# A change to a kernel

A Trainium2 kernel in Tile. Each change is traced through the code before it is run; then its result is given, and at the end why.

## The inputs

From the reference program:

~~~python
D_MODEL = 2048
BATCH = 1
SEQ = 1024
DEPTH = 1
D_MIX = D_MODEL
CONV_K = 4
S5_WIDTH = D_MIX // 4
S5_GROUP = 16
S5_NGROUPS = S5_WIDTH // S5_GROUP
S5_STATE = 64
S5_DT_MIN = 1e-3
S5_DT_MAX = 1e-1
ML_HEADS = 4
ML_DV = 192
ML_DQK = ML_DV // 2
ML_WIDTH = ML_HEADS * ML_DV
ML_QK_DIM = ML_HEADS * ML_DQK
ML_CHUNK = 64
SSD_WIDTH = D_MIX - S5_WIDTH - ML_WIDTH
SSD_HEADDIM = 64
SSD_HEADS = SSD_WIDTH // SSD_HEADDIM
SSD_GROUPS = 4
SSD_RATIO = SSD_HEADS // SSD_GROUPS
SSD_STATE = 128
SSD_CHUNK = 128
SSD_CONV_DIM = SSD_WIDTH + 2 * SSD_GROUPS * SSD_STATE
SSD_DT_MIN = 1e-3
SSD_DT_MAX = 1e-1
IN_SIZES = (S5_WIDTH, S5_WIDTH,
            2 * ML_QK_DIM, ML_WIDTH,
            ML_HEADS, ML_HEADS, ML_WIDTH,
            ML_WIDTH,
            SSD_CONV_DIM, SSD_HEADS, SSD_WIDTH)
N_IN = sum(IN_SIZES)
DEEPNORM_ALPHA = (2.0 * DEPTH) ** 0.25
DEEPNORM_BETA = (8.0 * DEPTH) ** -0.25
EPS = 1e-5
kernel_name = 'hybrid_s5_mlstm_ssd_parallel_heads'
~~~

The reference program's inputs, by name, type and shape:

~~~text
x: float32 [1, 1024, 2048]
w_in: float32 [1, 2048, 6676]
w_out: float32 [1, 2048, 2048]
ln_g: float32 [1, 2048]
ln_b: float32 [1, 2048]
s5_lambda_re: float32 [1, 32, 64]
s5_lambda_im: float32 [1, 32, 64]
s5_log_step: float32 [1, 32]
s5_b_re: float32 [1, 32, 64, 16]
s5_b_im: float32 [1, 32, 64, 16]
s5_c_re: float32 [1, 32, 16, 64]
s5_c_im: float32 [1, 32, 16, 64]
s5_d: float32 [1, 512]
s5_w_glu: float32 [1, 512, 512]
s5_b_glu: float32 [1, 512]
ml_conv_w: float32 [1, 4, 768]
ml_conv_b: float32 [1, 768]
ml_i_bias: float32 [1, 4]
ml_f_bias: float32 [1, 4]
ml_norm_g: float32 [1, 768]
ssd_conv_w: float32 [1, 4, 1792]
ssd_conv_b: float32 [1, 1792]
ssd_dt_bias: float32 [1, 12]
ssd_a_log: float32 [1, 12]
ssd_d: float32 [1, 12]
ssd_norm_g: float32 [1, 768]
~~~

## The kernel

This version passes the check below. Parts that the changes do not touch are left out, as marked.

~~~python
from contextlib import ExitStack, nullcontext
import concourse.bass as bass
import concourse.tile as tile
from concourse import mybir
from concourse.masks import make_identity
from concourse._compat import with_exitstack
F32 = mybir.dt.float32
F32R = mybir.dt.float32r
BF16 = mybir.dt.bfloat16
I32 = mybir.dt.int32
AF = mybir.ActivationFunctionType
ALU = mybir.AluOpType
PSUM = bass.MemoryType.PSUM
DRAM = bass.MemoryType.DRAM
P = 128
L = 1024
D = 2048
HT = 512
NK = 16
EPS = 1e-5
ALPHA = 2.0 ** 0.25
# ... lines 22 to 28 stand in the diff
    _COLS[_k] = (NCOL, _w)
    NCOL += _w
@with_exitstack
def hybrid_trunk(ctx: ExitStack, tc: tile.TileContext, a: dict, out: bass.AP, dbg=None):
    nc = tc.nc
    pe, act, dve, pool, sync = nc.tensor, nc.scalar, nc.vector, nc.gpsimd, nc.sync
    cp = ctx.enter_context(tc.tile_pool(name="cp", bufs=1))
# ... lines 36 to 43 stand in the diff
    if dbg is not None:
        mixT = dbg
    else:
        mixT = dr.tile([D, L], F32, name="mixT", tag="mixT")
    def gt(name, shape=(P, HT), dtype=F32):
        return gp.tile(list(shape), dtype, name=name, tag="g")
    def pm(name):
        return mx.tile([P, HT], F32, name=name, tag="mx")
    ident = cp.tile([P, P], F32, name="ident")
    make_identity(nc, ident)
    tri = cp.tile([P, P], F32, name="tri")
# ... lines 55 to 66 left out
    cols = cp.tile([P, NCOL], F32, name="cols")
    def col(nm, shape=None):
# ... lines 69 to 73 left out
    cw_s, cb_s = col("ssd_conv_w", 14), col("ssd_conv_b")
    cw_q, cb_q = col("ml_conv_w", 6), col("ml_conv_b")
    d_col, sg_col, mg_col = col("ssd_d"), col("ssd_norm_g"), col("ml_norm_g")
    bglu = col("s5_b_glu")
    def late_constants():
        sync.dma_start(out=cols, in_=a["cols"])
        sync.dma_start(out=gbias, in_=a["gate_bias"].partition_broadcast(P))
        sync.dma_start(out=nega, in_=a["ssd_a_log"].partition_broadcast(P))
        yield
        act.activation(out=nega, in_=nega, func=AF.Exp)
        dve.tensor_scalar_mul(nega, nega, -1.0)
        yield
    halo_s = cp.tile([P, 14, 3], F32, name="halo_s")
# ... lines 87 to 98 stand in the diff
        t = gt(nm, (np_, HT))
        sync.dma_start(out=t, in_=rowd[h][row].partition_broadcast(np_))
        return t
    s5d = {}
# ... lines 103 to 108 stand in the diff
        def __init__(self):
            self.q, self.acc = [], 0.0
        def add(self, gen, rate=1.0):
            self.q.append((gen, rate))
        def tick(self):
            if not self.q:
                return
            self.acc += self.q[0][1]
            while self.acc >= 1.0 and self.q:
# ... lines 118 to 123 stand in the diff
                    pass
            self.q, self.acc = [], 0.0
    bg = Background()
    warm = gt("warm", dtype=BF16)
    dve.memset(warm, 0.0)
    wps = mx.tile([P, HT], F32, name="warmp", tag="mx")
    for _ in range(NWARM):
        pe.matmul(wps, lhsT=warm[:, 0:P], rhs=warm, start=True, stop=True)
    def split(raw, th, tl):
        act.copy(out=th, in_=raw)
        dve.tensor_sub(out=tl, in0=raw, in1=th.bitcast(F32))
    class Tokens:
        def __init__(self, src, nm, early=False):
            self.src, self.nm, self.h, self.l, self.early = src, nm, [], [], early
        def load(self, kk):
            assert kk == len(self.h)
# ... lines 140 to 146 stand in the diff
            split(r, th, tl)
            self.h.append(th)
            self.l.append(tl)
        def load_early(self, kk):
            th = xp.tile([P, 2, HT], F32R, name=f"{self.nm}h{kk}", tag="xh")
            tl = xp.tile([P, 2, HT], F32R, name=f"{self.nm}l{kk}", tag="xl")
            if kk == 0:
                W.begin()
            for i in range(2):
                r = gt(f"{self.nm}r{kk}{i}")
                sync.dma_start(out=r, in_=self.src(kk)[:, i])
                split(r, th[:, i], tl[:, i])
                if kk == 0:
# ... lines 160 to 192 stand in the diff
            sync.dma_start(out=r[:, i], in_=src[:, i])
            split(r[:, i], th[:, i], tl[:, i])
        def next(self, ahead=True):
            if not self.ready:
                self.emit()
            t = self.ready.pop(0)
            if ahead and not self.ready and self.at < len(self.plan):
                self.emit()
            return t
    W = Weights()
    def plan_c(t):
        W.plan += [(a["w_c"][t, u], (P, 8, P)) for u in range(2)]
    def plan_t(src, N):
        W.plan += [(src[u], (P, 2, N)) for u in range(8)]
    def proj_c(X, nm):
        ps = pj.tile([P, HT], F32, name=nm + "p", tag="pj")
        for u in range(2):
            wh, wl = W.next()
            for k in range(8):
                K = u * 8 + k
                x_h, x_l = X.h[K // 2][:, K % 2, :], X.l[K // 2][:, K % 2, :]
                pe.matmul(ps, lhsT=wh[:, k, :], rhs=x_h, start=(K == 0), stop=False)
                pe.matmul(ps, lhsT=wh[:, k, :], rhs=x_l, start=False, stop=False)
                pe.matmul(ps, lhsT=wl[:, k, :], rhs=x_h, start=False, stop=(K == 15))
            if u == 0:
                bg.tick()
        return ps
    def proj_pair(X, N, nm, evac, toks, lead):
        ps = {t: pj.tile([P, HT], F32, name=f"{nm}p{t}", tag="pj") for t in toks}
        units = []
        for i in range(8 + lead):
            if i < 8:
                units.append(W.next())
            for t, u in ((toks[0], i), (toks[1], i - lead)):
                if not 0 <= u < 8:
                    continue
                wh, wl = units[u]
                for k in range(2):
                    s_h, s_l = X.h[u][:, k, t * P:(t + 1) * P], X.l[u][:, k, t * P:(t + 1) * P]
                    o = ps[t][:, :N]
                    K = 2 * u + k
# ... lines 234 to 240 left out
    def proj_t(X, N, nm, evac, toks=(0, 1, 2, 3), before=None, after=None):
        ps = {t: pj.tile([P, HT], F32, name=f"{nm}p{t}", tag="pj") for t in toks}
        for u in range(8):
            if before is not None:
                before(u)
            wh, wl = W.next()
            if u in (0, 7):
                order = [(t, k) for t in toks for k in range(2)]
            else:
                order = [(t, k) for k in range(2) for t in toks]
            for t, k in order:
                K = 2 * u + k
                s_h, s_l = X.h[u][:, k, t * P:(t + 1) * P], X.l[u][:, k, t * P:(t + 1) * P]
                o = ps[t][:, :N]
                pe.matmul(o, lhsT=s_h, rhs=wh[:, k, :], start=(K == 0), stop=False)
                pe.matmul(o, lhsT=s_h, rhs=wl[:, k, :], start=False, stop=False)
                pe.matmul(o, lhsT=s_l, rhs=wh[:, k, :], start=False, stop=(K == 15))
                if K == 15:
                    evac(t, ps[t])
            if after is not None:
                after(u)
            bg.tick()
    def conv(ps, halo, cw, cb, t, dest, nm):
        stg = sp.tile([P, 3 + HT], F32, name=nm + "st", tag="cst")
        act.copy(out=stg[:, 3:], in_=ps)
        pool.tensor_copy(out=stg[:, 0:3], in_=halo[:, t, :])
        pool.tensor_copy(out=halo[:, t, :], in_=stg[:, HT:HT + 3])
        c = gt(nm + "cv")
        dve.tensor_scalar(out=c, in0=stg[:, 0:HT], scalar1=cw[:, t, 0:1], scalar2=cb[:, t:t + 1], op0=ALU.mult, op1=ALU.add)
        for j in range(1, 4):
            dve.scalar_tensor_tensor(out=c, in0=stg[:, j:j + HT], scalar=cw[:, t, j:j + 1], in1=c, op0=ALU.mult, op1=ALU.add)
        act.activation(out=dest, in_=c, func=AF.Silu)
    def gates(h, G):
# ... lines 274 to 289 left out
        DT = sp.tile([P, 4, 12], F32, name=n + "DT", tag="DT")
        LC = gt(n + "LC", (P, 4, 68))
# ... lines 292 to 299 left out
        ps = pm(n + "cs")
        pe.matmul(ps[:, :144], lhsT=tri, rhs=LC[:, :, 0:36], start=True, stop=True)
        NC = sp.tile([P, 4, 36], F32, name=n + "NC", tag="NC")
# ... lines 303 to 307 left out
        act.copy(out=ac, in_=pr[0:12, :])
        sync.dma_start(out=rowd[h][0:12], in_=ac)
        b = gt(n + "b", (4, HT))
        act.copy(out=b, in_=pr[32:36, :])
        pt = pm(n + "t")
        for c in range(4):
            pe.transpose(pt[0:68, c * P:(c + 1) * P], LC[:, c, :], ident)
        lf = gt(n + "lf", (4, HT))
        act.copy(out=lf, in_=pt[32:36, :])
        ir = gt(n + "ir", (4, HT))
        act.copy(out=ir, in_=pt[64:68, :])
        return NC, b, lf, ir
    def ssd_super(h, sgp, tiles, DT, NC, ys):
        n = f"s{h}{sgp}"
        xs, BT, CT = tiles[0:3], tiles[3:5], tiles[5:7]
# ... lines 323 to 348 left out
        def fetch(k):
            pbs[k] = spread(h, 6 * sgp + k, n + f"A{k}")
# ... lines 351 to 372 left out
        def states(gg):
# ... lines 374 to 377 left out
            for c in range(4):
# ... lines 379 to 385 left out
                else:
                    for r in range(3):
                        sl = slice(64 * r, 64 * r + 64)
# ... lines 389 to 391 left out
        def ypair(t):
            y = pm(n + f"y{t}")
            ks = (2 * t, 2 * t + 1)
            for c in range(4):
                sl = slice(c * P, (c + 1) * P)
                for q, k in enumerate(ks):
                    pe.matmul(y[64 * q:64 * q + 64, sl], lhsT=dtx[:, c, k, :], rhs=Ms[k][:, sl], start=(c == 0), stop=False, skip_group_check=True)
            for c in range(4):
                sl = slice(c * P, (c + 1) * P)
# ... lines 401 to 440 left out
        yield
        yield
        ypair(1)
        yield
# ... lines 445 to 455 stand in the diff
        ps = pm(f"ms{h}")
        pe.matmul(ps, lhsT=ones, rhs=sm, start=True, stop=True)
        rs = gt(f"rs{h}")
        dve.tensor_scalar_add(rs, ps, EPS)
        act.activation(out=rs, in_=rs, func=AF.Sqrt)
        dve.reciprocal(rs, rs)
        yield
        for t in range(6):
            dve.scalar_tensor_tensor(out=yg[t], in0=yg[t], scalar=sg_col[:, t:t + 1], in1=rs, op0=ALU.mult, op1=ALU.mult)
            sync.dma_start(out=mixT[1280 + t * P:1280 + (t + 1) * P, h * HT:(h + 1) * HT], in_=yg[t])
            if t % 2:
                yield
    def ml_gates(h, G, NC, b, lf, ir, res):
# ... lines 469 to 482 left out
        Bj = sp.tile([P, 4, 4], F32, name=n + "Bj", tag="mBj")
        dve.tensor_tensor(out=Bj, in0=G[:, :, 16:20], in1=NC[:, :, 32:36], op=ALU.add)
        yield
        yield
        mt = pm(n + "mt")
        for c in range(4):
            pe.transpose(mt[:, 4 * c:4 * c + 4], m[:, c * P:(c + 1) * P], ident[0:4, 0:4])
        em = sp.tile([P, 16], F32, name=n + "em", tag="mem")
        act.activation(out=em, in_=mt[:, 0:16], func=AF.Exp, scale=-1.0)
        res += [Bj, em]
    def relay(dst, src, t):
        r = t * P
        while r < (t + 1) * P:
            hd = r // 96
# ... lines 497 to 504 stand in the diff
        Dm, qs, Pm, wk = [None] * 4, [None] * 4, [None] * 4, [None] * 4
        sprd = {}
        def fetch(hd):
            sprd[hd] = spread(h, 16 + hd, n + f"A2{hd}", 96), spread(h, 12 + hd, n + f"A{hd}")
        def scores(hd):
            E, Dm[hd] = sprd.pop(hd)
            act.activation(out=E, in_=E, func=AF.Exp)
            for c in range(4):
                sl = slice(c * P, (c + 1) * P)
                dve.scalar_tensor_tensor(out=Dm[hd][:, sl], in0=Dm[hd][:, sl], scalar=Bj[:, c, hd:hd + 1], in1=low, op0=ALU.add, op1=ALU.min)
# ... lines 515 to 518 left out
        def weigh(hd):
            pS = pm(n + f"S{hd}")
            for c in range(4):
                sl = slice(c * P, (c + 1) * P)
# ... lines 523 to 532 left out
        def chunk(c, hd):
            sl = slice(c * P, (c + 1) * P)
            v = vx[:, c, hd, :]
            po = pm(n + f"o{hd}{c}")
            first = h == 0 and c == 0
# ... lines 538 to 571 left out
        for c in range(4):
            for p in range(2):
                pool.tensor_copy(out=den[:, 4 * c + 2 * p:4 * c + 2 * p + 2], in_=hm[c][p][:, :, 192:193].rearrange("p a o -> p (a o)"))
        nd = sp.tile([P, 16], F32, name=n + "nd", tag="mnd")
        dve.scalar_tensor_tensor(out=nd, in0=den, scalar=-1.0, in1=den, op0=ALU.mult, op1=ALU.max)
        dve.tensor_tensor(out=nd, in0=nd, in1=em, op=ALU.max)
        dve.reciprocal(nd, nd)
        t1 = sp.tile([P, 16], F32, name=n + "t1", tag="mt1")
        dve.tensor_mul(out=t1, in0=nd, in1=nd)
        dve.tensor_mul(out=t1, in0=t1, in1=msq)
        dve.tensor_scalar(out=t1, in0=t1, scalar1=1.0 / 192.0, scalar2=EPS, op0=ALU.mult, op1=ALU.add)
        act.activation(out=t1, in_=t1, func=AF.Sqrt)
# ... lines 584 to 598 stand in the diff
            w = 1
            for x_ in shape[1:]:
                w *= x_
# ... lines 602 to 607 left out
            if len(shape) == 3:
                v = v.rearrange("p (x y) -> p x y", x=shape[1])
            return v.bitcast(dtype) if dtype != F32 else v
        mul, add, sub = ALU.mult, ALU.add, ALU.subtract
        MAGIC = 12582912.0
        def ts(o, i, s1, o1, s2=None, o2=None):
# ... lines 614 to 624 left out
        def exp_acc(x, p, wk):
            y, k, f, k1, e, i1 = wk
# ... lines 627 to 649 left out
        for t_, nm in ((b1, "s5_b1"), (b2, "s5_b2"), (c1, "s5_c1"), (c2, "s5_c2")):
# ... lines 651 to 661 left out
        x2, r2 = st((P, 2, 32)), st((P, 2, 32))
        tt(x2[:, 0, :], lre, step, mul)
        ts(x2[:, 1, :], x2[:, 0, :], 8.0, mul)
        exp_acc(x2, r2, [st((P, 2, 32)) for _ in range(5)] + [st((P, 2, 32), I32)])
        dve.tensor_copy(out=rho, in_=r2[:, 1, :])
        yield
        th = st()
        tt(th, lim, step, mul)
        n, y, z, sn, cs = (st() for _ in range(5))
# ... lines 671 to 685 left out
        fl, odd, sg, f2, no = (st() for _ in range(5))
# ... lines 687 to 757 left out
        for _ in range(3):
# ... lines 759 to 791 left out
        act.copy(out=f1[0:64], in_=bfr[0:64])
        act.copy(out=f1[64:128], in_=bfi[64:128])
        act.copy(out=f2_[0:64], in_=bfi[0:64])
        act.copy(out=f2_[64:128], in_=bfr[64:128])
        act.mul(a2[0:64], afi[0:64], -1.0)
        act.copy(out=a2[64:128], in_=afi[64:128])
# ... lines 798 to 817 left out
        for sb in range(8):
            g4 = slice(4 * sb, 4 * sb + 4)
            sh = [P, 4, 8, 16]
# ... lines 821 to 845 left out
    def s5_batch(sb, gT, ctx_):
        n = f"s5m{sb}"
        bt, hf = sb // 2, sb % 2
        def ld(nm):
            t_ = gt(n + nm)
            sync.dma_start(out=t_, in_=s5d[nm][sb])
            return t_
        def ld_half(nm, r0):
            t_ = gt(n + nm)
            for q in (0, 64):
# ... lines 856 to 867 stand in the diff
        for g in range(4):
            pe.transpose(ps[:, g * P:(g + 1) * P], up[:, g * P:(g + 1) * P], ident)
        U = gt(n + "U")
        act.copy(out=U, in_=ps)
# ... lines 872 to 876 left out
        A = pm(n + "b")
# ... lines 878 to 881 left out
        act.copy(out=As[64:128], in_=A[0:64])
# ... lines 883 to 891 left out
        act.copy(out=ws[64:128], in_=w[0:64])
        x1, x2, X = gt(n + "x1"), gt(n + "x2"), gt(n + "X", (P, 4, P))
# ... lines 894 to 900 left out
        K = s5d["K"]
# ... lines 902 to 905 left out
        ps = pm(n + "y")
        for g in range(4):
            sl = slice(g * P, (g + 1) * P)
# ... lines 909 to 927 left out
    def s5_mix(gT):
        for b in range(4):
            gT.append([gt(f"gT{b}{h}") for h in range(2)])
        ctxs = [{} for _ in range(4)]
        gens = [s5_batch(sb, gT, ctxs[sb // 2]) for sb in range(8)]
        live, t = [], 0
        while gens or live:
            if gens and t % 2 == 0:
                live.append(gens.pop(0))
            live = [g for g in live if next(g, live) is not live]
            t += 1
            yield
    def glu_split(h, gT, gs):
        gs += [[], []]
        for k in range(4):
            th, tl = gt(f"ggh{h}{k}", dtype=F32R), gt(f"ggl{h}{k}", dtype=F32R)
            split(gT[k][h], th, tl)
            gs[0].append(th)
            gs[1].append(tl)
            if k % 2:
                yield
    def glu(h, gT, gs):
        gh, gl = gs
        for u in range(2):
            wh, wl = W.next()
            for nn in range(2):
                nb = 2 * u + nn
                ps = pj.tile([P, HT], F32, name=f"glu{h}{nb}", tag="pj")
                for k in range(4):
                    sl = slice(nn * P, nn * P + P)
                    pe.matmul(ps, lhsT=wh[:, k, sl], rhs=gh[k], start=(k == 0), stop=False)
                    pe.matmul(ps, lhsT=wh[:, k, sl], rhs=gl[k], start=False, stop=False)
                    pe.matmul(ps, lhsT=wl[:, k, sl], rhs=gh[k], start=False, stop=(k == 3))
                sg = gt(f"gsg{h}{nb}")
                act.activation(out=sg, in_=ps, func=AF.Sigmoid, bias=bglu[:, nb:nb + 1])
                sz = gt(f"gsz{h}{nb}")
                sync.dma_start(out=sz, in_=s5d["z"][nb * P:(nb + 1) * P, h * HT:(h + 1) * HT])
                dve.tensor_mul(out=sg, in0=sg, in1=gT[nb][h])
# ... lines 966 to 1008 stand in the diff
            act.copy(out=vx[:, t, 0:2, 0:192], in_=ps[:, 20:404].rearrange("p (a b) -> p a b", b=192))
        def ev_b(t, ps):
            act.copy(out=vx[:, t, 2:4, 0:192], in_=ps[:, 0:384].rearrange("p (a b) -> p a b", b=192))
        proj_t(X, 404, f"vga{h}", ev_a)
        DT, LC = gates(h, G)
        cu = []
        def late(u):
            if u == 3:
# ... lines 1017 to 1046 stand in the diff
            ps = proj_c(X, f"qk{h}_{t}")
            dst = gt(f"qk{h}_{t}")
            conv(ps, halo_q, cw_q, cb_q, t, dst, f"qc{h}{t}")
# ... lines 1050 to 1085 stand in the diff
        dve.bn_aggr(out=mv, in_=st[t])
        rs = sp.tile([P, 1], F32, name=f"lrs{h}{t}", tag="lrs")
        dve.tensor_scalar_add(rs, mv[:, 1:2], EPS)
        act.activation(out=rs, in_=rs, func=AF.Sqrt)
        dve.reciprocal(rs, rs)
        return mv, rs
    def layer_norm(h, t, r, st, ready=None):
        mv, rs = ready or ln_stats(h, t, st)
        for nb in range(4):
            o = r[t][nb]
            dve.scalar_tensor_tensor(out=o, in0=o, scalar=mv[:, 0:1], in1=lng[nb], op0=ALU.subtract, op1=ALU.mult)
            dve.scalar_tensor_tensor(out=o, in0=o, scalar=rs, in1=lnb[nb], op0=ALU.mult, op1=ALU.add)
            sync.dma_start(out=out[h * HT + t * P:h * HT + (t + 1) * P, nb * HT:(nb + 1) * HT], in_=o)
            yield
    def outproj(h, X, Xn):
        r = [[None] * 4 for t in range(4)]
        st = [sp.tile([P, 4, 6], F32, name=f"bst{h}{t}", tag=f"bst{t}") for t in range(4)]
        for nb in range(4):
# ... lines 1104 to 1113 left out
            if h == 1 and nb == 3:
# ... lines 1115 to 1118 left out
                bg.add(layer_norm(h, 1, r, st))
                proj_pair(X, HT, f"op{h}{nb}b", ev, (2, 3), 4)
                bg.drain()
                with tc.high_priority():
                    sts = [ln_stats(h, t, st) for t in (2, 3)]
                for t in (2, 3):
                    for _ in layer_norm(h, t, r, st, sts[t - 2]):
                        pass
            else:
                def after(u):
                    if u == 2:
                        residual(range(4))
# ... lines 1131 to 1152 stand in the diff
def _lay_out(inp):
    import numpy as np
    g = {k: np.asarray(v) for k, v in inp.items()}
    r = {}
    x = g["x"][0]
    r["x"] = np.ascontiguousarray(x)
    r["xT"] = np.ascontiguousarray(x.T.reshape(8, 2, P, 2, HT).transpose(3, 0, 2, 1, 4))
    w = g["w_in"][0]
    o = _OFF
    cols = [o["xbc"] + P * t for t in range(14)] + [o["qk"] + P * t for t in range(6)] + [o["sz"] + P * t for t in range(6)] + [o["s5z"] + P * t for t in range(4)]
    r["w_c"] = np.ascontiguousarray(np.stack([w[:, c:c + P].reshape(2, 8, P, P).transpose(0, 2, 1, 3) for c in cols]))
# ... lines 1164 to 1171 stand in the diff
    r["ssd_a_log"] = g["ssd_a_log"][0]
    r["ssd_conv_w"] = np.ascontiguousarray(g["ssd_conv_w"][0].reshape(4, 14, P).transpose(2, 1, 0))
    r["ssd_conv_b"] = np.ascontiguousarray(g["ssd_conv_b"][0].reshape(14, P).T)
    r["ml_conv_w"] = np.ascontiguousarray(g["ml_conv_w"][0].reshape(4, 6, P).transpose(2, 1, 0))
    r["ml_conv_b"] = np.ascontiguousarray(g["ml_conv_b"][0].reshape(6, P).T)
    r["ssd_d_col"] = np.ascontiguousarray(np.repeat(g["ssd_d"][0], 64).reshape(6, P).T)
    r["ssd_norm_g"] = np.ascontiguousarray(g["ssd_norm_g"][0].reshape(6, P).T)
    r["ml_norm_g"] = np.ascontiguousarray(g["ml_norm_g"][0].reshape(6, P).T)
    def dup(v):
        return np.concatenate([v.T, v.T], 0)
    def stack(u, v):
        return np.ascontiguousarray(np.concatenate([u, v], 1).transpose(1, 0, 2))
# ... lines 1184 to 1186 left out
    r["s5_c1"], r["s5_c2"] = stack(cr, ci), stack(ci, cr)
    r["s5_d"] = g["s5_d"][0].reshape(32, 16)
    r["w_glu"] = np.ascontiguousarray(g["s5_w_glu"][0].reshape(4, P, 2, 256).transpose(2, 1, 0, 3))
    cat = {
# ... lines 1191 to 1193 left out
        "s5_b_glu": np.ascontiguousarray(g["s5_b_glu"][0].reshape(4, P).T),
        "s5_lre": dup(g["s5_lambda_re"][0]), "s5_lim": dup(g["s5_lambda_im"][0]),
        "s5_lst": np.repeat(g["s5_log_step"][0][None, :], P, 0),
    }
    r["cols"] = np.ascontiguousarray(np.concatenate([cat[k] for k in _COLS], 1))
# ... lines 1199 to 1205 stand in the diff
    import concourse.bacc as _bacc
    import concourse.tile as _tile
    from concourse import mybir as _mybir
    from concourse.bass_utils import run_bass_kernel_spmd as _run
# ... lines 1210 to 1212 left out
    for name in _ORDER:
        v = _np.ascontiguousarray(laid[name])
        arrays[f"in_{name}_dram"] = v
        args[name] = nc.dram_tensor(f"in_{name}_dram", v.shape, _mybir.dt.from_np(v.dtype), kind="ExternalInput").ap()
    o = nc.dram_tensor("out_0_dram", (L, D), F32, kind="ExternalOutput").ap()
# ... lines 1218 to 1221 left out
~~~

## The check

Each version is built for the chip and then run in the instruction-level simulator with its race detector on. The run must end, and the outputs must be finite and agree with the reference within bounds. A version can fail by a data race, a semaphore race, a deadlock, NaN or inf, wrong values, a read of memory that it has not written, or a refusal by the build. The simulator fills memory that was never written with NaN and refuses most reads of bytes that still belong to an earlier tile. Tile gives a tile its slot at its first write; tiles of one tag take their slots in the order in which the code first writes them, while other ready work may be reordered; a deadlock over slots is found when the kernel is built.

## Change 1, to the kernel above

~~~diff
--- before.py
+++ after.py
@@ -22,7 +22,7 @@
 QSC = 96.0 ** -0.5
 NEG = -1.0e30
 NWARM = 8
-NG = 28
+NG = 25
 _W = dict(ssd_conv_w=56, ssd_conv_b=14, ml_conv_w=24, ml_conv_b=6, ssd_d=6, ssd_norm_g=6, ml_norm_g=6, s5_b_glu=4, s5_lre=32, s5_lim=32, s5_lst=32)
 _COLS, NCOL = {}, 0
 for _k, _w in _W.items():
@@ -36,8 +36,6 @@
     xp = ctx.enter_context(tc.tile_pool(name="xp", bufs=8))
     wp = ctx.enter_context(tc.tile_pool(name="wp", bufs=3))
     gp = ctx.enter_context(tc.tile_pool(name="gp", bufs=NG))
-    sp = ctx.enter_context(tc.tile_pool(name="sp", bufs=2))
-    hp = ctx.enter_context(tc.tile_pool(name="hp", bufs=1))
     pj = ctx.enter_context(tc.tile_pool(name="pj", bufs=4, space=PSUM))
     mx = ctx.enter_context(tc.tile_pool(name="mx", bufs=4, space=PSUM))
     dr = ctx.enter_context(tc.tile_pool(name="dr", bufs=1, space=DRAM))
@@ -87,12 +85,8 @@
     halo_q = cp.tile([P, 6, 3], F32, name="halo_q")
     pool.memset(halo_s, 0.0)
     pool.memset(halo_q, 0.0)
-    st_s = cp.tile([P, 768], F32, name="st_s")
-    st_m = cp.tile([96, 4, 193], F32, name="st_m")
     mcar = cp.tile([4, 1], F32, name="mcar")
     pool.memset(mcar, 0.0)
-    vx = cp.tile([P, 4, 4, 193], F32, name="vx")
-    pool.memset(vx[:, :, :, 192:193], 1.0)
     rho = cp.tile([P, 32], F32, name="rho")
     rowd = [dr.tile([20, HT], F32, name=f"rowd{h}", tag=f"rowd{h}") for h in range(2)]
     def spread(h, row, nm, np_=P):
@@ -103,6 +97,9 @@
     for nm in ("R", "O", "T"):
         s5d[nm] = dr.tile([8, P, HT], F32, name="s5" + nm, tag="s5" + nm)
     s5d["K"] = dr.tile([240, HT], F32, name="s5K", tag="s5K")
+    og = dr.tile([L, 768], F32, name="og", tag="og")
+    zg = dr.tile([L, 768], F32, name="zg", tag="zg")
+    szd = dr.tile([768, L], F32, name="szd", tag="szd")
     s5d["u"] = dr.tile([L, HT], F32, name="s5u", tag="s5u")
     s5d["z"] = dr.tile([HT, L], F32, name="s5z", tag="s5z")
     class Background:
@@ -118,6 +115,11 @@
                 self.acc -= 1.0
                 if next(self.q[0][0], self) is self:
                     self.q.pop(0)
+        def finish(self, gen):
+            while any(g is gen for g, _ in self.q):
+                for _ in self.q[0][0]:
+                    pass
+                self.q.pop(0)
         def drain(self):
             for g, _ in self.q:
                 for _ in g:
@@ -140,7 +142,7 @@
             if self.early:
                 self.load_early(kk)
                 return
-            r = wp.tile([P, 2, HT], F32, name=f"{self.nm}r{kk}", tag="wr")
+            r = wp.tile([P, 2, HT], F32, name=f"{self.nm}r{kk}", tag="wr", bufs=4)
             sync.dma_start(out=r, in_=self.src(kk))
             th = xp.tile([P, 2, HT], F32R, name=f"{self.nm}h{kk}", tag="xh")
             tl = xp.tile([P, 2, HT], F32R, name=f"{self.nm}l{kk}", tag="xl")
@@ -160,33 +162,44 @@
                     W.piece(i)
             self.h.append(th)
             self.l.append(tl)
+    def fetch(item, n):
+        src, shape, *more = item
+        r = wp.tile(list(shape), F32, name=n + "r", tag="wr", bufs=4)
+        sync.dma_start(out=r, in_=src)
+        if more:
+            src2, op, keep = more
+            r2 = wp.tile(list(shape), F32, name=n + "q", tag="wr", bufs=4)
+            sync.dma_start(out=r2, in_=src2)
+            dve.tensor_tensor(out=r, in0=r, in1=r2, op=op)
+            if keep is not None:
+                sync.dma_start(out=keep, in_=r)
+        return r
     class Weights:
         def __init__(self):
             self.plan, self.ready, self.at, self.spare = [], [], 0, set()
         def emit(self):
             if self.at in self.spare:
-                src, shape = self.plan[self.at]
-                n = f"w{self.at}"
+                item, n = self.plan[self.at], f"w{self.at}"
                 self.at += 1
-                r = wp.tile(list(shape), F32, name=n + "r", tag="wr")
-                sync.dma_start(out=r, in_=src)
+                r = fetch(item, n)
                 th, tl = ([gt(f"{n}{x}{i}", dtype=F32R) for i in range(2)] for x in "hl")
                 for i in range(2):
                     split(r[:, i], th[i], tl[i])
                 self.ready.append((th, tl))
                 return
-            src, (r, th, tl) = self.alloc()
-            sync.dma_start(out=r, in_=src)
+            item, n = self.plan[self.at], f"w{self.at}"
+            r = fetch(item, n)
+            th, tl = self.parts()
             split(r, th, tl)
             self.ready.append((th, tl))
-        def alloc(self):
+        def parts(self):
+            shape, n = list(self.plan[self.at][1]), f"w{self.at}"
+            self.at += 1
+            return wp.tile(shape, F32R, name=n + "h", tag="wh"), wp.tile(shape, F32R, name=n + "l", tag="wl")
+        def begin(self):
             src, shape = self.plan[self.at]
-            n = f"w{self.at}"
-            self.at += 1
-            return src, (wp.tile(list(shape), F32, name=n + "r", tag="wr"), wp.tile(list(shape), F32R, name=n + "h", tag="wh"),
-                         wp.tile(list(shape), F32R, name=n + "l", tag="wl"))
-        def begin(self):
-            self.first = self.alloc()
+            r = wp.tile(list(shape), F32, name=f"w{self.at}r", tag="wr", bufs=4)
+            self.first = src, (r, *self.parts())
             self.ready.append(self.first[1][1:])
         def piece(self, i):
             src, (r, th, tl) = self.first
@@ -445,11 +458,13 @@
         ypair(2)
     def ssd_finish(h, yg):
         sm = gt(f"sm{h}")
-        act.activation(out=sm, in_=yg[0], func=AF.Square)
-        for t in range(1, 6):
-            sq = gt(f"sq{h}{t}")
-            act.activation(out=sq, in_=yg[t], func=AF.Square)
-            pool.tensor_add(out=sm, in0=sm, in1=sq)
+        for t in range(6):
+            z = gt(f"szs{h}{t}")
+            sync.dma_start(out=z, in_=szd[t * P:(t + 1) * P, h * HT:(h + 1) * HT])
+            dve.tensor_mul(out=yg[t], in0=yg[t], in1=z)
+            act.activation(out=z if t else sm, in_=yg[t], func=AF.Square)
+            if t:
+                dve.tensor_add(out=sm, in0=sm, in1=z)
             if t % 2:
                 yield
         yield
@@ -497,8 +512,9 @@
             e = min((hd + 1) * 96, (t + 1) * P)
             sync.dma_start(out=dst[hd][r - hd * 96:e - hd * 96, :], in_=src[r - t * P:e - t * P, :])
             r = e
-    def ml_mix(h, qT, kT, Bj, em, res):
+    def ml_mix(h, qT, kT, mlg, res):
         n = f"m{h}"
+        Bj, em = mlg
         hm = [[None, None] for _ in range(4)]
         msq = sp.tile([P, 16], F32, name=n + "msq", tag="msq")
         dec = sp.tile([96, 4, 4], F32, name=n + "dec", tag="mdec")
@@ -584,15 +600,32 @@
         dve.reciprocal(t1, t1)
         dve.tensor_mul(out=nd, in0=nd, in1=t1)
         res += [hm, nd]
-    def ml_finish(h, hm):
-        for t in range(6):
-            pt = pm(f"mf{h}{t}")
-            for c in range(4):
-                pe.transpose(pt[:, c * P:(c + 1) * P], hm[c][t // 3].rearrange("p a b -> p (a b)")[:, (t % 3) * P:(t % 3 + 1) * P], ident)
-            o = gt(f"mo{h}{t}")
-            dve.tensor_scalar_mul(o, pt, mg_col[:, t:t + 1])
-            sync.dma_start(out=mixT[HT + t * P:HT + (t + 1) * P, h * HT:(h + 1) * HT], in_=o)
-            yield
+    def ml_finish(h, mm):
+        hm, s = mm
+        hg = [[None, None] for _ in range(4)]
+        for p in range(2):
+            for t in range(4):
+                sg, sz = gt(f"sgo{h}{p}{t}", (P, 2, 192)), gt(f"mzs{h}{p}{t}", (P, 2, 192))
+                rows, cs = slice(h * HT + t * P, h * HT + (t + 1) * P), slice(384 * p, 384 * p + 384)
+                sync.dma_start(out=sg.rearrange("p a b -> p (a b)"), in_=og[rows, cs])
+                sync.dma_start(out=sz.rearrange("p a b -> p (a b)"), in_=zg[rows, cs])
+                for q in range(2):
+                    dve.scalar_tensor_tensor(out=sg[:, q, :], in0=hm[t][p][:, q, 0:192], scalar=s[:, 4 * t + 2 * p + q:4 * t + 2 * p + q + 1],
+                                             in1=sg[:, q, :], op0=ALU.mult, op1=ALU.mult)
+                dve.tensor_mul(out=sg, in0=sg, in1=sz)
+                hg[t][p] = sg.rearrange("p a b -> p (a b)")
+                if t % 2:
+                    yield
+            for t in range(3 * p, 3 * p + 3):
+                yield from mf_tile(h, hg, t)
+    def mf_tile(h, hg, t):
+        pt = pm(f"mf{h}{t}")
+        for c in range(4):
+            pe.transpose(pt[:, c * P:(c + 1) * P], hg[c][t // 3][:, (t % 3) * P:(t % 3 + 1) * P], ident)
+        o = gt(f"mo{h}{t}")
+        dve.tensor_scalar_mul(o, pt, mg_col[:, t:t + 1])
+        sync.dma_start(out=mixT[HT + t * P:HT + (t + 1) * P, h * HT:(h + 1) * HT], in_=o)
+        yield
     def s5_setup():
         cur = [None, HT, 0]
         def st(shape=(P, 32), dtype=F32):
@@ -856,12 +889,13 @@
                 sync.dma_start(out=t_[q:q + 64], in_=s5d["T"][sb, r0:r0 + 64])
             return t_
         if hf == 0:
-            ctx_["ub"] = sp.tile([P, 8, P], F32, name=n + "u", tag="s5u", bufs=1)
-            sync.dma_start(out=ctx_["ub"], in_=s5d["u"].rearrange("(j s) c -> j s c", s=8)[:, :, bt * P:(bt + 1) * P])
-        ub = ctx_["ub"]
+            ctx_["ub"] = [gt(n + f"u{i}", (P, 4, P)) for i in range(2)]
+            for i in range(2):
+                sync.dma_start(out=ctx_["ub"][i], in_=s5d["u"].rearrange("(j s) c -> j s c", s=8)[:, 4 * i:4 * i + 4, bt * P:(bt + 1) * P])
         up = gt(n + "up")
-        pool.tensor_copy(out=up.rearrange("p (g s c) -> p g s c", g=4, s=8),
-                         in_=ub[:, :, 64 * hf:64 * hf + 64].rearrange("p s (g c) -> p g s c", g=4))
+        for i in range(2):
+            pool.tensor_copy(out=up.rearrange("p (g s c) -> p g s c", g=4, s=8)[:, :, 4 * i:4 * i + 4, :],
+                             in_=ctx_["ub"][i][:, :, 64 * hf:64 * hf + 64].rearrange("p s (g c) -> p g s c", g=4))
         R = ld("R")
         yield
         ps = pm(n + "U")
@@ -966,43 +1000,167 @@
                 pool.tensor_mul(out=sg, in0=sg, in1=sz)
                 sync.dma_start(out=mixT[nb * P:(nb + 1) * P, h * HT:(h + 1) * HT], in_=sg)
             bg.tick()
+    GT, GC = 2, [(26, 27), (28, 29), (20, 21), (22, 23), (24, 25)]
+    ORDER = (1, 2, 5, 6, 3, 7, 4)
+    sub, add = ALU.subtract, ALU.add
+    def quarters(src, shape, n):
+        k1, k2 = (dr.tile(list(shape), F32, name=n + x, tag=n + x) for x in "pq")
+        return {1: (src(0, 0), shape), 2: (src(1, 0), shape), 5: (src(0, 1), shape, src(0, 0), sub, k1), 6: (src(1, 1), shape, k1, sub, k2),
+                3: (src(1, 1), shape), 7: (src(1, 1), shape, src(0, 1), sub, None), 4: (k2, shape, src(1, 0), sub, None)}
+    wt = [[quarters(lambda k, c, g=g, u=u: a["w_gt"][g, c, 4 * k + u], (P, 2, HT), f"tg{g}{u}") for u in range(4)] for g in range(GT)]
+    wc = [quarters(lambda k, c, p=p: a["w_c"][p[c], k], (P, 8, P), f"cg{p[0]}") for p in GC]
+    def left(u):
+        x = lambda h, k: a["xT"][h, 4 * k + u]
+        s1, s2 = (dr.tile([P, 2, HT], F32, name=f"xs{u}{i}", tag=f"xs{u}{i}") for i in range(2))
+        sh = (P, 2, HT)
+        return {1: (x(0, 0), sh), 2: (x(0, 1), sh), 5: (x(1, 0), sh, x(1, 1), add, s1), 6: (s1, sh, x(0, 0), sub, s2),
+                3: (x(0, 1), sh, s2, sub, None), 7: (x(0, 0), sh, x(1, 0), sub, None), 4: (x(1, 1), sh)}
+    xs = [left(u) for u in range(4)]
+    def stages(i):
+        t, c = [("t", g) for g in range(GT)], [("c", g) for g in range(len(GC))]
+        return c + t if i == 4 else t + c
+    for i in ORDER:
+        for kind, g in stages(i):
+            W.plan += [wt[g][u][i] for u in range(4)] if kind == "t" else [wc[g][i]]
+    class Operand:
+        def __init__(self, i):
+            self.i, self.h, self.l = i, [], []
+        def load(self, u):
+            n = f"p{self.i}{u}"
+            r = fetch(xs[u][self.i], n)
+            th = xp.tile([P, 2, HT], F32R, name=n + "h", tag="xh")
+            tl = xp.tile([P, 2, HT], F32R, name=n + "l", tag="xl")
+            split(r, th, tl)
+            self.h.append(th)
+            self.l.append(tl)
+    def put_t(g, half, blk, t, c):
+        rows = slice(half * HT + t * P, half * HT + (t + 1) * P)
+        if g == 0 and blk == 1:
+            sync.dma_start(out=s5d["u"][rows, :], in_=c)
+        elif g == 0:
+            act.activation(out=c, in_=c, func=AF.Sigmoid)
+            sync.dma_start(out=og[rows, 0:HT], in_=c)
+        elif blk == 0:
+            act.activation(out=c, in_=c, func=AF.Silu)
+            sync.dma_start(out=zg[rows, 0:HT], in_=c)
+        else:
+            act.activation(out=c[:, 0:256], in_=c[:, 0:256], func=AF.Silu)
+            act.activation(out=c[:, 256:512], in_=c[:, 256:512], func=AF.Sigmoid)
+            sync.dma_start(out=zg[rows, HT:768], in_=c[:, 0:256])
+            sync.dma_start(out=og[rows, HT:768], in_=c[:, 256:512])
+    def put_c(g, half, blk, c):
+        t = GC[g][blk]
+        act.activation(out=c, in_=c, func=AF.Silu)
+        cols_ = slice(half * HT, (half + 1) * HT)
+        if t >= 26:
+            sync.dma_start(out=s5d["z"][(t - 26) * P:(t - 25) * P, cols_], in_=c)
+        else:
+            sync.dma_start(out=szd[(t - 20) * P:(t - 19) * P, cols_], in_=c)
+    def block(nxt):
+        nstate = 0
+        state = {}
+        setup = s5_setup()
+        bg.add(late_constants(), 0.5)
+        bg.add(setup, 0.42)
+        gT = []
+        def new(n):
+            nonlocal nstate
+            nstate += 1
+            return zp.tile([P, HT], F32, name=n, tag="state") if nstate <= 48 else gt(n)
+        def evac(i, key, ps, put):
+            n = f"e{i}{key[0]}{key[1]}{key[2]}"
+            if i == 1:
+                state[key] = [new(n), None]
+                act.copy(out=state[key][0], in_=ps)
+                return
+            sa, sn = state[key]
+            if i == 2:
+                c = gt(n)
+                dve.tensor_add(out=c, in0=sa, in1=ps)
+                put(0, 0, c)
+            elif i == 5:
+                state[key][1] = new(n)
+                act.copy(out=state[key][1], in_=ps)
+            elif i == 6:
+                dve.tensor_add(out=sa, in0=sa, in1=ps)
+                dve.tensor_add(out=sn, in0=sn, in1=sa)
+            elif i == 3:
+                c = gt(n)
+                dve.tensor_add(out=c, in0=sn, in1=ps)
+                put(0, 1, c)
+            elif i == 7:
+                dve.tensor_add(out=sn, in0=sn, in1=ps)
+                dve.tensor_add(out=sa, in0=sa, in1=ps)
+                put(1, 1, sn)
+            else:
+                dve.tensor_sub(out=sa, in0=sa, in1=ps)
+                put(1, 0, sa)
+        def prod_t(i, X, g, before=None, after=None):
+            ps = [pj.tile([P, HT], F32, name=f"b{i}{g}{t}", tag="pj") for t in range(4)]
+            for u in range(4):
+                if before is not None:
+                    before(u)
+                wh, wl = W.next()
+                order = [(t, k) for t in range(4) for k in range(2)] if u in (0, 3) else [(t, k) for k in range(2) for t in range(4)]
+                for t, k in order:
+                    K = 2 * u + k
+                    s_h, s_l = X.h[u][:, k, t * P:(t + 1) * P], X.l[u][:, k, t * P:(t + 1) * P]
+                    pe.matmul(ps[t], lhsT=s_h, rhs=wh[:, k, :], start=(K == 0), stop=False)
+                    pe.matmul(ps[t], lhsT=s_h, rhs=wl[:, k, :], start=False, stop=False)
+                    pe.matmul(ps[t], lhsT=s_l, rhs=wh[:, k, :], start=False, stop=(K == 7))
+                    if K == 7:
+                        evac(i, ("t", g, t), ps[t], lambda half, blk, c: put_t(g, half, blk, t, c))
+                if after is not None:
+                    after(u)
+                bg.tick()
+        def prod_c(i, X, g):
+            ps = pj.tile([P, HT], F32, name=f"b{i}c{g}", tag="pj")
+            wh, wl = W.next()
+            for K in range(8):
+                x_h, x_l = X.h[K // 2][:, K % 2, :], X.l[K // 2][:, K % 2, :]
+                pe.matmul(ps, lhsT=wh[:, K, :], rhs=x_h, start=(K == 0), stop=False)
+                pe.matmul(ps, lhsT=wh[:, K, :], rhs=x_l, start=False, stop=False)
+                pe.matmul(ps, lhsT=wl[:, K, :], rhs=x_h, start=False, stop=(K == 7))
+            evac(i, ("c", g, 0), ps, lambda half, blk, c: put_c(g, half, blk, c))
+            bg.tick()
+        X = Tokens(lambda u: xs[u][1][0], "p1", True)
+        for j, i in enumerate(ORDER):
+            if i == 4:
+                bg.finish(setup)
+                bg.add(s5_mix(gT), 0.8)
+            Xn = Operand(ORDER[j + 1]) if i != 4 else None
+            order = stages(i)
+            for m, (kind, g) in enumerate(order):
+                if kind == "c":
+                    prod_c(i, X, g)
+                    if Xn is not None and g < 4:
+                        Xn.load(g)
+                else:
+                    if i == 4 and m == len(order) - 1:
+                        for u in range(4):
+                            nxt.load(u)
+                    prod_t(i, X, g, X.load if i == 1 and g == 0 else None, (lambda u: nxt.load(4 + u)) if i == 4 and m == len(order) - 1 else None)
+            X = Xn
+        return gT
     def sg_tiles(sgp):
         return [3 * sgp + i for i in range(3)] + [6 + 2 * sgp, 7 + 2 * sgp] + [10 + 2 * sgp, 11 + 2 * sgp]
     for h in range(2):
-        plan_t(a["w_s5u"], HT)
-        for t in range(4):
-            plan_c(26 + t)
         plan_t(a["w_vga"], 404)
-        plan_t(a["w_t384"][0], 384)
+        plan_t(a["w_vgb"], 384)
+        for t in range(14, 20):
+            plan_c(t)
+        if h == 0:
+            for _ in range(2):
+                W.plan += [(a["w_glu"][u], (P, 4, 256)) for u in range(2)]
         for t in sg_tiles(0):
             plan_c(t)
-        if h == 1:
-            for _ in range(2):
-                W.plan += [(a["w_glu"][u], (P, 4, 256)) for u in range(2)]
-        for t in sg_tiles(1):
+        for t in sg_tiles(1)[:3]:
             plan_c(t)
-        for t in range(14, 26):
-            plan_c(t)
-        for i in range(1, 5):
-            plan_t(a["w_t384"][i], 384)
+        plan_t(a["w_x4"], HT)
     for nb in (0, 1, 2, 3, 0, 1, 2, 3, 3):
         plan_t(a["w_out"][nb], HT)
     W.spare = {len(W.plan) - 8 + i for i in (3, 4, 5)}
-    def half(h, X, Xn, pre, first):
-        def ev_u(t, ps):
-            u = gt(f"uo{h}{t}")
-            act.copy(out=u, in_=ps)
-            sync.dma_start(out=s5d["u"][h * HT + t * P:h * HT + (t + 1) * P, :], in_=u)
-        proj_t(X, HT, f"su{h}", ev_u, before=first)
-        gT, gs = [], [[], []]
-        if h == 1:
-            bg.add(s5_mix(gT))
-        for t in range(4):
-            ps = proj_c(X, f"s5z{h}_{t}")
-            z = gt(f"s5zs{h}{t}")
-            act.activation(out=z, in_=ps, func=AF.Silu)
-            sync.dma_start(out=s5d["z"][t * P:(t + 1) * P, h * HT:(h + 1) * HT], in_=z)
-            bg.tick()
+    def half(h, X, Xn, gT):
         G = sp.tile([P, 4, 20], F32, name=f"G{h}", tag="G")
         def ev_a(t, ps):
             dve.tensor_tensor(out=G[:, t, :], in0=ps[:, 0:20], in1=gbias, op=ALU.add)
@@ -1017,30 +1175,14 @@
                 cu.extend(cumulate(h, LC))
         proj_t(X, 384, f"vgb{h}", ev_b, after=late)
         NC, b, lf, ir = cu
-        yg, mlg = [], []
-        def xbc(sgp):
-            tiles = []
-            for t in sg_tiles(sgp):
-                ps = proj_c(X, f"xbc{h}_{t}")
-                dst = gt(f"xc{h}_{t}")
-                conv(ps, halo_s, cw_s, cb_s, t, dst, f"xb{h}{t}")
-                tiles.append(dst)
-                bg.tick()
-            return tiles
-        if h == 1:
+        yg, mlg, mm = [], [], []
+        if h == 0:
+            bg.drain()
+        mg = ml_gates(h, G, NC, b, lf, ir, mlg)
+        bg.add(mg)
+        gs = [[], []]
+        if h == 0:
             bg.add(glu_split(0, gT, gs[0]))
-        tiles = xbc(0)
-        bg.drain()
-        if h == 1:
-            bg.add(glu_split(1, gT, gs[1]))
-            glu(0, gT, gs[0])
-            bg.drain()
-            glu(1, gT, gs[1])
-        bg.add(ml_gates(h, G, NC, b, lf, ir, mlg))
-        bg.add(ssd_super(h, 0, tiles, DT, NC, yg), 1.5)
-        tiles = xbc(1)
-        bg.drain()
-        bg.add(ssd_super(h, 1, tiles, DT, NC, yg), 1.5)
         qT = [gt(f"qT{h}{i}", (96, HT)) for i in range(4)]
         kT = [gt(f"kT{h}{i}", (96, HT)) for i in range(4)]
         for t in range(6):
@@ -1050,36 +1192,45 @@
             relay(qT if t < 3 else kT, dst, t % 3)
             bg.tick()
         bg.drain()
-        mm = []
-        bg.add(ml_mix(h, qT, kT, mlg[0], mlg[1], mm), 1.4)
-        for t in range(6):
-            ps = proj_c(X, f"sz{h}_{t}")
-            z = gt(f"szs{h}{t}")
-            act.activation(out=z, in_=ps, func=AF.Silu)
-            dve.tensor_mul(out=yg[t], in0=yg[t], in1=z)
+        if h == 0:
+            bg.add(glu_split(1, gT, gs[1]))
+            glu(0, gT, gs[0])
+            bg.drain()
+            glu(1, gT, gs[1])
+        def finish_conv(ps, t):
+            dst = gt(f"xc{h}_{t}")
+            conv(ps, halo_s, cw_s, cb_s, t, dst, f"xb{h}{t}")
+            return dst
+        def xbc(ts):
+            tiles = []
+            for t in ts:
+                tiles.append(finish_conv(proj_c(X, f"xbc{h}_{t}"), t))
+                bg.tick()
+            return tiles
+        mix = ml_mix(h, qT, kT, mlg, mm)
+        bg.add(mix, 1.4)
+        tiles = xbc(sg_tiles(0))
+        bg.finish(mix)
+        bg.add(ml_finish(h, mm), 2.4)
+        bg.add(ssd_super(h, 0, tiles, DT, NC, yg), 2.4)
+        tiles = xbc(sg_tiles(1)[:3])
+        ts = sg_tiles(1)[3:]
+        ps = [pj.tile([P, HT], F32, name=f"xbc{h}_{t}p", tag="pj") for t in ts]
+        for u in range(8):
+            wh, wl = W.next()
+            order = [(q, k) for q in range(4) for k in range(2)] if u in (0, 7) else [(q, k) for k in range(2) for q in range(4)]
+            for q, k in order:
+                K, sl = 2 * u + k, slice(q * P, (q + 1) * P)
+                x_h, x_l = X.h[u][:, k, :], X.l[u][:, k, :]
+                pe.matmul(ps[q], lhsT=wh[:, k, sl], rhs=x_h, start=(K == 0), stop=False)
+                pe.matmul(ps[q], lhsT=wh[:, k, sl], rhs=x_l, start=False, stop=False)
+                pe.matmul(ps[q], lhsT=wl[:, k, sl], rhs=x_h, start=False, stop=(K == 15))
+                if K == 15:
+                    tiles.append(finish_conv(ps[q], ts[q]))
+            Xn.load(u)
             bg.tick()
-        bg.drain()
-        hm, s = mm
-        bg.add(ssd_finish(h, yg))
-        hg = [[None, None] for _ in range(4)]
-        for p in range(2):
-            def ev_o(t, ps):
-                sg = gt(f"sgo{h}{p}{t}", (P, 384))
-                act.activation(out=sg, in_=ps[:, 0:384], func=AF.Sigmoid)
-                hg[t][p] = gt(f"hg{h}{p}{t}", (P, 2, 192))
-                for q in range(2):
-                    dve.scalar_tensor_tensor(out=hg[t][p][:, q, :], in0=hm[t][p][:, q, 0:192], scalar=s[:, 4 * t + 2 * p + q:4 * t + 2 * p + q + 1],
-                                             in1=sg[:, q * 192:(q + 1) * 192], op0=ALU.mult, op1=ALU.mult)
-            proj_t(X, 384, f"o{h}{p}", ev_o)
-        for p in range(2):
-            def ev_z(t, ps):
-                sz = gt(f"mzs{h}{p}{t}", (P, 384))
-                act.activation(out=sz, in_=ps[:, 0:384], func=AF.Silu)
-                o = hg[t][p].rearrange("p a b -> p (a b)")
-                dve.tensor_mul(out=o, in0=o, in1=sz)
-            proj_t(X, 384, f"z{h}{p}", ev_z, after=Xn.load if p == 1 else None)
-        bg.drain()
-        bg.add(ml_finish(h, hg))
+        bg.add(ssd_super(h, 1, tiles, DT, NC, yg), 1.8)
+        bg.add(ssd_finish(h, yg), 1.8)
     lng, lnb = [], []
     def ln_stats(h, t, st):
         mv = sp.tile([P, 2], F32, name=f"mv{h}{t}", tag="mv")
@@ -1131,22 +1282,30 @@
                     if h == 0 and nb == 3:
                         Xn.load(u)
                 proj_t(X, HT, f"op{h}{nb}", ev, after=after)
-            if h == 0 and nb == 0:
+            if h == 0 and nb == 2:
                 bg.drain()
                 for j in range(4):
                     for lst, nm in ((lng, "ln_g"), (lnb, "ln_b")):
-                        t_ = gt(f"{nm}{j}")
+                        t_ = rp.tile([P, HT], F32, name=f"{nm}{j}", tag="ln") if len(lng) + len(lnb) < 7 else gt(f"{nm}{j}")
                         sync.dma_start(out=t_, in_=a[nm][j * HT:(j + 1) * HT].partition_broadcast(P))
                         lst.append(t_)
         if h == 0:
             for t in range(4):
                 bg.add(layer_norm(h, t, r, st))
     mixsrc = lambda h: lambda kk: mixT[kk * 256:(kk + 1) * 256, h * HT:(h + 1) * HT].rearrange("(two p) n -> p two n", p=P)
-    X = [Tokens(lambda kk, h=h: a["xT"][h, kk], f"x{h}", h == 0) for h in range(2)] + [Tokens(mixsrc(h), f"y{h}") for h in range(2)]
-    bg.add(late_constants())
-    bg.add(s5_setup(), 0.85)
-    half(0, X[0], X[1], None, X[0].load)
-    half(1, X[1], X[2], None, None)
+    X = [Tokens(lambda kk, h=h: a["xT"][h, kk], f"x{h}") for h in range(2)] + [Tokens(mixsrc(h), f"y{h}") for h in range(2)]
+    with tc.tile_pool(name="zp", bufs=24) as zp:
+        gT = block(X[0])
+    sp = ctx.enter_context(tc.tile_pool(name="sp", bufs=2))
+    hp = ctx.enter_context(tc.tile_pool(name="hp", bufs=1))
+    st_s = hp.tile([P, 768], F32, name="st_s")
+    with tc.tile_pool(name="vp", bufs=1) as vp:
+        st_m = vp.tile([96, 4, 193], F32, name="st_m")
+        vx = vp.tile([P, 4, 4, 193], F32, name="vx")
+        pool.memset(vx[:, :, :, 192:193], 1.0)
+        half(0, X[0], X[1], gT)
+        half(1, X[1], X[2], None)
+    rp = ctx.enter_context(tc.tile_pool(name="rp", bufs=7))
     outproj(0, X[2], X[3])
     outproj(1, X[3], None)
 _OFF = dict(s5u=0, s5z=512, qk=1024, v=1792, i=2560, f=2564, o=2568, mz=3336, xbc=4104, dt=5896, sz=5908)
@@ -1164,8 +1323,10 @@
     def tm(m):
         return np.ascontiguousarray(m.reshape(8, 2, P, m.shape[1]).transpose(0, 2, 1, 3))
     r["w_vga"] = tm(np.concatenate([w[:, o["dt"]:o["dt"] + 12], w[:, o["f"]:o["f"] + 4], w[:, o["i"]:o["i"] + 4], w[:, o["v"]:o["v"] + 384]], 1))
-    r["w_t384"] = np.stack([tm(w[:, c:c + 384]) for c in (o["v"] + 384, o["o"], o["o"] + 384, o["mz"], o["mz"] + 384)])
-    r["w_s5u"] = tm(w[:, 0:512])
+    r["w_vgb"] = tm(w[:, o["v"] + 384:o["v"] + 768])
+    z2 = np.concatenate([w[:, o["mz"] + 512:o["mz"] + 768], w[:, o["o"] + 512:o["o"] + 768]], 1)
+    r["w_gt"] = np.stack([np.stack([tm(w[:, o["o"]:o["o"] + 512]), tm(w[:, 0:512])]), np.stack([tm(w[:, o["mz"]:o["mz"] + 512]), tm(z2)])])
+    r["w_x4"] = tm(np.concatenate([w[:, o["xbc"] + P * t:o["xbc"] + P * t + P] for t in (8, 9, 12, 13)], 1))
     wo = g["w_out"][0]
     r["w_out"] = np.stack([tm(wo[:, c * HT:(c + 1) * HT]) for c in range(4)])
     r["gate_bias"] = np.concatenate([g["ssd_dt_bias"][0], g["ml_f_bias"][0], g["ml_i_bias"][0]])
@@ -1199,7 +1360,7 @@
     r["ln_g"] = g["ln_g"][0]
     r["ln_b"] = g["ln_b"][0]
     return {k: r[k] for k in _ORDER}
-_ORDER = ["x", "xT", "w_c", "w_vga", "w_t384", "w_s5u", "w_out", "w_glu", "gate_bias", "ssd_a_log", "cols",
+_ORDER = ["x", "xT", "w_c", "w_vga", "w_vgb", "w_gt", "w_x4", "w_out", "w_glu", "gate_bias", "ssd_a_log", "cols",
           "s5_b1", "s5_b2", "s5_c1", "s5_c2", "s5_d", "ln_g", "ln_b"]
 def kernel(**inputs):
     import numpy as _np
~~~

### Trace

1. Hunks, in order.
- `NG = 25`: tag "g" drops from 28 to 25 slots of 2 KiB.
- `sp`, `hp`, `st_s`, `st_m` and `vx` move to after the new block; `og`, `zg` and `szd` are new DRAM tiles.
- `Background.finish` is added.
- Tag "wr" gets `bufs=4`; `fetch` may take two "wr" tiles, combine them on the Vector engine and store the result with `keep`.
- `Weights.alloc` becomes `parts`; `begin` is rewritten.
- `ssd_finish` and `ml_finish` now load gate data from DRAM; `mf_tile` is new.
- `s5_batch` holds `ub` as two "g" tiles.
- New seven-product block: `quarters`, `left`, `Operand`, `put_t`, `put_c`, `block`, with pool `zp`, tag "state", `bufs=24`.
- Plan order, `half`, the LN constants in `rp` (7 slots) and the host layout (`w_vgb`, `w_gt`, `w_x4`) change.

2. Is the seven-product algebra right? Let A be the x quarters (token half, K half) and B the weight quarters (K half, column block).
- Operands: 1 is A11·B11; 2 is A12·B21; 5 is S1·T1 with S1=A21+A22 and T1=B12−B11; 6 is S2·T2 with S2=S1−A11 and T2=B22−T1; 3 is (A12−S2)·B22; 7 is (A11−A21)·(B22−B12); 4 is A22·(T2−B21).
- `evac`: product 1 sets sa=P1. Product 2 puts P1+P2 as block (0,0). Product 5 sets sn=P5. Product 6 makes sa=P1+P6 and sn=P5+P1+P6. Product 3 puts sn+P3 as (0,1). Product 7 adds P7 to both and puts sn as (1,1). Product 4 puts sa−P4 as (1,0).
These are the Winograd identities, so the values agree.

3. Do the kept DRAM sums exist before they are read? `s1` is stored when operand 5 loads (during product 2) and read for operand 6 (during product 5). `k1` is stored in stage 5 and read in stage 6; `k2` is stored in stage 6 and read in stage 4. `ORDER = (1, 2, 5, 6, 3, 7, 4)` writes each before its read, and Tile tracks a RAW dependency through the tile.

4. Layouts. `w_gt[0]` holds o[0:512] and s5u; `w_gt[1]` holds mz[0:512] and the pair mz[512:768], o[512:768]. `put_t` sends g=0 blk 1 to `s5d["u"]`, g=0 blk 0 through Sigmoid to `og[:, 0:512]`, g=1 blk 0 through Silu to `zg`, and splits g=1 blk 1 at column 256. That matches. `put_c` maps 26..29 to z and 20..25 to `szd`. `sg_tiles(1)[3:]` is 8, 9, 12, 13, as in `w_x4`. Plan order (vga, vgb, 14..19, glu twice when h is 0, seven xbc, three xbc, x4) is the order of consumption in `half`.

5. xp slots: an operand takes 4 of 8 "xh", the next one 4. In the final stage `nxt.load(0..3)` takes the four slots freed by operand 7, and `nxt.load(4 + u)` follows the last use of `X.h[u]`. This fits.

6. "wr": a combined fetch takes two of four slots, freed by its own split. A split waits only for a "wh" slot held by earlier matmuls. No cycle arises from this tag alone.

7. Space during the block: gp 25×2 = 50 KiB, xp 2×8×4 = 64, wp (4+3+3)×4 = 40, zp 24×2 = 48, giving 202 KiB plus cp. The Trainium skill gives about 208 KiB usable. cp's constants lie partly in the left-out lines, so the total cannot be formed; nothing printed exceeds the limit.

8. Does "state" have enough slots? Keys: `GT` = 2 groups × 4 row tiles = 8 for kind "t", and `len(GC)` = 5 for kind "c", so 13 keys. Each key calls `new(n)` twice: at i=1 for `state[key][0]` and at i=5 for `state[key][1]`. Total 26 tiles.
- `return zp.tile(...) if nstate <= 48 else gt(n)`: nstate only reaches 26, so the `gt` branch never runs and all 26 go to `zp`.
- `with tc.tile_pool(name="zp", bufs=24) as zp`: 24 slots.

9. When is the first state tile released? Run by hand:
- i=1: sa of 13 keys, slots 1..13.
- i=2: reads sa into a "g" tile; sa stays live, being updated at i=6 and read by the last `tensor_sub` at i=4.
- i=5: sn for t keys are numbers 14..21, for c0..c2 numbers 22..24. All 24 slots are now full. Key c3 is number 25 and c4 number 26.
- An sn tile ends with `put(1, 1, sn)` at i=7 and an sa tile with `put(1, 0, sa)` at i=4. No state tile has its last access at i=5 or i=6.
So `act.copy(out=state[key][1], in_=ps)` for c3 needs a slot that frees at i=7 at the earliest.

10. Can reordering get to i=7 without that copy? c3 and c4 of product 5 keep their `pj` tiles, because their only evacuations are these copies. `pj` has `bufs=4`, so 2 remain. Product 6 begins with `prod_t`, g=0, with four accumulators: t0 and t1 get slots, t2 gets none.
- Could t0 and t1 finish ahead? They need units u=0..3. "wh" has 3 slots, and unit 0's slot frees only after t2 and t3 multiply with it. Unit 3 therefore cannot be split, and neither accumulator reaches `K == 7`.
- So no evacuation of product 6 occurs. Product 7's tiles come later in the order of first writes for "pj" too, so no sn is released.
The cycle is closed: c3's copy waits for a "state" slot; that release waits for product 7; product 7 waits for `pj` slots; those wait for c3's and c4's copies.

11. Does another release help? The background work (`s5_setup`, constants) uses neither "state" nor `pj` in the printed lines, and the pool's exit comes after the whole block. Tile's release of a tile depends on all of its accessors, so an early release is impossible.

12. Remaining places, briefly. LN: 8 tiles, the first 7 from `rp` (7 slots) and the eighth from "g", so that count is right, unlike the state count. `mlg` is filled before `ml_mix` starts, by `bg.drain()`. The 25 "g" slots in `half` cannot be totalled from the printed lines.

13. Weighing: algebra, layouts and plan order hold. The state pool is two tiles short, 26 live against 24 slots, on every schedule, and the scheduler should find it at build time before anything runs. The forecast is a deadlock over slots.

Verdict before the run: it deadlocks (chance of passing: 3 in 100).

### Result

The version deadlocked.

~~~text
DeadlockException: Deadlock detected!
Tile e5c30_1964 (needed by I-1965, InstTensorCopy from kernel.py::1083) is waiting for a slot of tag 'state' of pool 'zp' (bufs=24); all of that tag's slots are held by e1c00_512, e1c10_565, e1c20_604, e1c30_666, e1c40_705, e1t00_321, e1t01_329, e1t02_337, e1t03_345, e1t10_455, e1t11_463, e1t12_471, e1t13_479, e5c00_1803, e5c10_1859, e5c20_1906, e5t00_1476, e5t01_1484, e5t02_1492, e5t03_1500, e5t10_1742, e5t11_1750, e5t12_1758, e5t13_1766.
Tile b602_2015 (needed by I-2039, InstMatmult from kernel.py::1108) is waiting for a slot of tag 'pj' of pool 'pj' (bufs=4); all of that tag's slots are held by b5c3_1929, b5c4_1976, b600_2013, b601_2014.
Tile w42h_2097 (needed by I-2099, InstTensorCopy from kernel.py::135) is waiting for a slot of tag 'wh' of pool 'wp' (bufs=3); all of that tag's slots are held by w39h_1983, w40h_2023, w41h_2063.
Tile w45q_2218 (needed by I-2219, InstDMACopy from kernel.py::172) is waiting for a slot of tag 'wr' of pool 'wp' (bufs=4); all of that tag's slots are held by w42r_2091, w43r_2136, w44r_2182, w45r_2216.
If the tiles on a line above must be live at the same time, raise bufs= for their tag or give some of them another tag.
  line 1379, in kernel: with _tile.TileContext(nc) as tc:
~~~

## Trying a fix

Steps 8 to 10 found this fault: e5c30 is state tile 25, and the message lists 13 e1 and 11 e5 holders of the 24 slots. The repair must house e5c30 and e5c40; `nstate <= 24` uses the existing `gt` branch and adds no SBUF.

~~~diff
--- before.py
+++ after.py
@@ -1067,5 +1067,5 @@
             nonlocal nstate
             nstate += 1
-            return zp.tile([P, HT], F32, name=n, tag="state") if nstate <= 48 else gt(n)
+            return zp.tile([P, HT], F32, name=n, tag="state") if nstate <= 24 else gt(n)
         def evac(i, key, ps, put):
             n = f"e{i}{key[0]}{key[1]}{key[2]}"
~~~

Exactly 24 tiles then use "state", and the last two, both written in product 5, use "g" and end at their stores in product 7, before `s5_mix` starts. The risk is tag "g": beside `s5_setup`, whose tiles lie partly in left-out lines, 23 of its 25 slots remain. Raising `bufs` to 26 would instead add 4 KiB to 202 KiB plus cp, close to or above the 208 KiB. The smaller risk is taken here. Chance of passing: 85 in 100.

The patched version passed the check.

The run confirms that the deadlock is gone, that the space fits, and that tag "g" carries the two spilled tiles beside `s5_setup`, whose lines are partly left out; the patched version was not run on a chip. The patch cures the fault. It gives up two of 25 "g" slots from product 5 to product 7 and no part of the change.

## Why change 1 failed

The rule that decides the case comes from the check's description of slots and from the message: a tile waits for a slot of its own tag, so tiles that must be live together may not outnumber its `bufs`. A spill threshold above `bufs` gives no relief when more than `bufs` tiles are needed before the first release. Before the change there was no tag "state"; an evacuation such as `ev_u` ended at its store, and no partial result was kept across products.

On a chip. The build stops while the instructions are being ordered, so no program exists and nothing reaches a chip.

The trace in hindsight. Steps 8 to 10 decided it, and their count and chain hold against the message.

Step 6 is false in "freed by its own split": `r2` is freed by `dve.tensor_tensor`, and `r` also waits for the `keep` DMA where there is one. Its next sentence is false too: a weight split also needs a "wl" slot, and the split in `Operand.load` waits for "xh" and "xl" slots. Neither changes the forecast.

The algebra, layouts and space of steps 2 to 7 and the "g" demand left open in step 12 are settled by the pass of the patched version, which differs from the failing one in one constant; steps 7 and 12 leaned partly on left-out lines. No second fault showed.

To carry over. When a pool has a spill to another tag past a count, compare that threshold with the pool's `bufs` and with the number of tiles live before the first release. Then follow the blocked copy to the PSUM slots it leaves held.
